# A change to a kernel

A Trainium2 kernel in raw Bass. Each change is traced through the code before it is run; then its result is given, and at the end why.

## The inputs

From the reference program:

~~~python
D_MODEL = 1024
BATCH = 1
SEQ = 256
DEPTH = 4
CHUNK = 64
N_MIXERS = 3
HEAD_DIM = 64
N_HEADS = D_MODEL // HEAD_DIM
FOX_BLOCK = 128
B_LEFT_CHUNKS = 8
REL_CLIP = 128
C_KV_HEADS = N_HEADS // 8
C_GROUP = N_HEADS // C_KV_HEADS
C_WINDOW = 128
C_LEFT_CHUNKS = C_WINDOW // CHUNK - 1
ROPE_THETA = 10000.0
D_FF = 2816
CONV_WIDTH = 3
PLE_DIM = 256
EPS = 1e-6
FORGET_BIAS = 4.0
N_A = (DEPTH + 2) // 3
N_B = (DEPTH + 1) // 3
N_C = DEPTH // 3
kernel_name = "hybrid_streaming_fox_relpos_swa_convffn"
_drawn_inputs = setup_inputs
def setup_inputs(seed: int = 0) -> dict:
    key = jax.random.key(seed)
    ks = jax.random.split(key, 24)
    f32 = jnp.float32
    D = D_MODEL
    nrm = lambda k, shape, s: jax.random.normal(k, shape, f32) * s
    gain = lambda k, shape: 1.0 + 0.05 * jax.random.normal(k, shape, f32)
    c_cols = D + 2 * C_KV_HEADS * HEAD_DIM
    return {
        "x": nrm(ks[0], (BATCH, SEQ, D), 1.0),
        "p": nrm(ks[1], (DEPTH, BATCH, SEQ, PLE_DIM), 1.0),
        "attn_norm": gain(ks[2], (DEPTH, D)),
        "w_in_a": nrm(ks[3], (N_A, D, 3 * D + N_HEADS), D ** -0.5),
        "b_f": FORGET_BIAS + 0.5 * jax.random.normal(ks[4], (N_A, N_HEADS), f32),
        "qn_a": gain(ks[5], (N_A, HEAD_DIM)),
        "kn_a": gain(ks[6], (N_A, HEAD_DIM)),
        "w_in_b": nrm(ks[7], (N_B, D, 3 * D), D ** -0.5),
        "rel_bias": nrm(ks[8], (N_B, 2 * REL_CLIP + 1, N_HEADS), 0.5),
        "qn_b": gain(ks[9], (N_B, HEAD_DIM)),
        "kn_b": gain(ks[10], (N_B, HEAD_DIM)),
        "w_in_c": nrm(ks[11], (N_C, D, c_cols), D ** -0.5),
        "sinks": nrm(ks[12], (N_C, N_HEADS), 0.5),
        "qn_c": gain(ks[13], (N_C, HEAD_DIM)),
        "kn_c": gain(ks[14], (N_C, HEAD_DIM)),
        "w_o": nrm(ks[15], (DEPTH, D, D), D ** -0.5),
        "ffn_norm": gain(ks[16], (DEPTH, D)),
        "w_up": nrm(ks[17], (DEPTH, D, 2 * D_FF), D ** -0.5),
        "conv_w": nrm(ks[18], (DEPTH, CONV_WIDTH, 2 * D_FF), CONV_WIDTH ** -0.5),
        "conv_b": nrm(ks[19], (DEPTH, 2 * D_FF), 0.01),
        "w_down": nrm(ks[20], (DEPTH, D_FF, D), D_FF ** -0.5),
        "ple_norm": gain(ks[21], (DEPTH, D)),
        "w_ple_gate": nrm(ks[22], (DEPTH, D, D), D ** -0.5),
        "w_ple_proj": nrm(ks[23], (DEPTH, PLE_DIM, D), PLE_DIM ** -0.5),
    }
def setup_inputs(seed=0):
    import zlib
    import numpy as np
    out = dict(_drawn_inputs(seed))
    spreads = {}
    factors = {'qn_a': 3.612,
     'kn_a': 4.14,
     'qn_b': 8.0,
     'kn_b': 8.0,
     'sinks': 8.0,
     'qn_c': 8.0,
     'kn_c': 8.0,
     'conv_b': 4.768,
     'ple_norm': 3.917}
    for name, (base, spread) in spreads.items():
        noise = np.random.default_rng([zlib.crc32(name.encode()), seed]).standard_normal(out[name].shape)
        drawn = base * np.exp(spread * noise) if base else spread * noise
        out[name] = __import__('jax').numpy.asarray(drawn.astype(out[name].dtype))
    for name, factor in factors.items():
        out[name] = (out[name] * factor).astype(out[name].dtype)
    return out
~~~

## The kernel

This version passes the check below. Parts that the changes do not touch are left out, as marked.

~~~python
from contextlib import ExitStack
import concourse.bass as bass
from concourse import mybir
import numpy as np
F32 = mybir.dt.float32
F32R = mybir.dt.float32r
ALU = mybir.AluOpType
ACT = mybir.ActivationFunctionType
AX = mybir.AxisListType
P = 128
D = 1024
SEQ = 256
DEPTH = 4
TT = SEQ // P
KC = D // P
HEADS = 16
HD = 64
# ... lines 18 to 26 left out
HALF = UNIT // 2
# ... lines 28 to 30 left out
ROW_UNITS = 4
DOWN_UNITS = FC // 2
DOWN_TAIL = 3
FIRST_IN, FIRST_O, FIRST_PLE, FIRST_UP, FIRST_DOWN, FIRST_GATE = [], [], [], [], [], []
# ... lines 35 to 49 left out
SEQUENCE = {m: [(0, 0), (1, 0), (0, 1), (1, 1)] + [(i, t) for i in range(2, len(b)) for t in range(TT)]
            for m, b in BLOCKS.items()}
FIRST_BLOCK = [sum(len(BLOCKS[m]) for m in MIXER[:i]) for i in range(DEPTH)]
ITEMS = {m: [s for s in SEQUENCE[m] if b[s[0]][0] != "v"] for m, b in BLOCKS.items()}
VS = {m: [s for s in SEQUENCE[m] if "v" in b[s[0]][0]] for m, b in BLOCKS.items()}
FIRST_ITEM = [sum(len(ITEMS[m]) for m in MIXER[:i]) for i in range(DEPTH)]
FIRST_V = [sum(len(VS[m]) for m in MIXER[:i]) for i in range(DEPTH)]
# ... lines 57 to 62 stand in the diff
STEP_PIECES = {FOX: {0: (8, 9), 1: (10, 11), 2: (12,), 3: (13,), 4: (14,), 5: (15,)}, SWA: {0: (3,)}}
STEP_PIECES[REL] = STEP_PIECES[FOX]
ITEMS_AFTER_PIECE = {FOX: {1: (2,), 3: (3,), 6: (4,), 7: (5,)}, SWA: {0: (2,), 1: (3,)}}
# ... lines 66 to 86 left out
class Chain:
    def __init__(self, engine, sem):
        self.engine, self.sem, self.n = engine, sem, 0
    def inc(self, ins):
        ins.then_inc(self.sem, 1)
        self.n += 1
    def wait(self):
        self.engine.wait_ge(self.sem, self.n)
def over_units(engine, first, count, body, peel=False):
# ... lines 96 to 103 left out
        for j in range(RING):
            call(j, i)
    for j in range(turns * RING, count):
# ... lines 107 to 130 stand in the diff
        p_hi = sb("p_hi", [P, 2, SEQ], F32R)
# ... lines 132 to 137 stand in the diff
        nmax = sb("nmax", [P, 2, HEADS])
        den = sb("den", [P, 2, HEADS])
        esink = sb("esink", [P, 2, HEADS])
        bf = sb("bf", [HEADS, 2])
# ... lines 142 to 158 left out
        v_hi = sb("v_hi", [P, TT, D], F32R)
        v_lo = sb("v_lo", [P, TT, D], F32R)
        pT_hi = sb("pT_hi", [P, 2, 2, 3 * P], F32R)
        pT_lo = sb("pT_lo", [P, 2, 2, 3 * P], F32R)
        qn = sb("qn", [P, 3, 512])
        with ExitStack() as only_fox:
            fz = sb("fz", [HEADS, SEQ], F32, only_fox)
            fe = sb("fe", [HEADS, SEQ], F32, only_fox)
            fmin = sb("fmin", [HEADS, SEQ], F32, only_fox)
# ... lines 168 to 180 left out
        sq = tok_row[:, 0:512]
        sc_tok = tok_row[:, 512:512 + 4 * 3 * P].rearrange("p (b n) -> p b n", b=4)
        sc_gain = gain[:, 0:2 * 3 * P].rearrange("p (b n) -> p b n", b=2)
        def sc(m, h):
            slot = h % SC[m]
            return sc_tok[:, slot, :] if slot < 4 else sc_gain[:, slot - 4, :]
        psum = ctx.enter_context(nc.psum_tensor("bank", [P, 8, 512], F32))
        bank = [psum[:, i, :] for i in range(8)]
        acc, aux = bank[:4], bank[4:]
# ... lines 190 to 197 left out
        def in_bank(i, t):
            return acc[2 * t + i] if i < 2 else acc[2 + t] if i == 3 else acc[t]
        def item_bank(m, i):
            if m == SWA and i >= 4:
                return acc[i - 4]
            return aux[i - 2] if 2 <= i < 4 else aux[2 + i % 2]
        def rstd_count(L, i):
            return FIRST_ITEM[L] + RSTD_ORDER[MIXER[L]].index(i) + 1
        def value_bank(pair):
            return aux[2 + pair % 2]
        def pt_bank(h):
            return acc[2 + h % 2]
# ... lines 210 to 212 left out
        o_banks = [acc[0], acc[1], aux[0], aux[1]]
        ple_banks = [aux[2], aux[3], acc[2], acc[3]]
        def row_bank(n, t, b):
            return (o_banks if n % 3 == 1 else acc)[2 * t + b]
        raw_landed = [sem(f"raw_landed{i}") for i in range(RAW)]
# ... lines 218 to 228 stand in the diff
        p_landed = sem("p_landed")
        rel_landed = [sem("rel_landed0"), sem("rel_landed1")]
        stored = [sem("stored0"), sem("stored1")]
        sink_ready = sem("sink_ready")
        wf_hi_ready = sem("wf_hi_ready")
        wf_zero = sem("wf_zero")
        wf_ready = sem("wf_ready")
        zero_ready = sem("zero_ready")
# ... lines 237 to 242 stand in the diff
        hT_ready = sem("hT_ready")
        half_done = sem("half_done")
        tile_done = sem("tile_done")
        in_done = sem("in_done")
        sq_ready = sem("sq_ready")
        hsum_ready = sem("hsum_ready")
        hrstd_ready = sem("hrstd_ready")
        raw_ready = sem("raw_ready")
# ... lines 251 to 256 left out
        v_hi_ready = sem("v_hi_ready")
# ... lines 258 to 260 left out
        f_done = sem("f_done")
        f_z = sem("f_z")
# ... lines 263 to 297 left out
        dve_own = sem("dve_own")
# ... lines 299 to 316 left out
        def item_cols(m, n):
            return item_heads(m, ITEMS[m][n][0]) * HD
# ... lines 319 to 324 left out
        block = ctx.enter_context(nc.Block())
        @block.sync
# ... lines 327 to 337 stand in the diff
            with sp.Fori(1, turns) as i:
                for j in range(RAW):
                    sp.wait_ge(lo_ready, i * RAW + (j - RAW + 1))
                    sp.dma_start(w_raw[:, j, :], weights[i * RAW + j]).then_inc(raw_landed[j], 16)
            for g in range(turns * RAW, 2 * UNITS):
                sp.wait_ge(lo_ready, g - RAW + 1)
                sp.dma_start(w_raw[:, g % RAW, :], weights[g]).then_inc(raw_landed[g % RAW], 16)
            for t in range(TT):
                for b in range(2):
                    c = slice(b * 512, (b + 1) * 512)
                    sp.wait_ge(x_ready, 4 * (3 * DEPTH - 1) + 2 * t + b + 1)
                    sp.dma_start(out[t * P:(t + 1) * P, c], x[:, t, c]).then_inc(stored[t], 16)
            for t in range(TT):
                sp.wait_ge(stored[t], 32)
        @block.scalar
        def _(act):
            own = Chain(act, act_own)
            def split_hi(u, slot, half, first=False, halves=(0, 1)):
                for q in halves:
                    raw, loads = half(q)
                    act.wait_ge(raw_landed[raw], loads * 16)
                    if not first and q == halves[0]:
                        act.wait_ge(unit_used, u - (RING - 1))
                    nc.scalar.activation(w_hi[:, slot, q * HALF:(q + 1) * HALF], w_raw[:, raw, :], ACT.Copy).then_inc(hi_ready, 1)
# ... lines 362 to 371 left out
            def square(n, t):
                for b in range(2):
                    c = slice(b * 512, (b + 1) * 512)
                    if n:
                        act.wait_ge(x_ready, 4 * (n - 1) + 2 * t + b + 1)
                    else:
                        act.wait_ge(x_landed[2 * t + b], 16)
                    ins = nc.scalar.activation(tok[:, t, c], x[:, t, c], ACT.Square, scale=D ** -0.5,
                                               accum_out=ssq[:, t, b:b + 1])
                ins.then_inc(ssq_ready, 1)
            def round_hT(n, t, parts=(0, 1)):
# ... lines 383 to 389 stand in the diff
                                                       ACT.Copy, scale=gain0[:, k:k + 1])
                        ins.then_inc(hT_hi_ready, 1)
                        continue
                    nc.scalar.activation(hT_hi[:, 4 * b:4 * b + 4, t * P:(t + 1) * P],
                                         row_bank(n, t, b)[:, :].rearrange("p (c s) -> p c s", c=4),
                                         ACT.Copy).then_inc(hT_hi_ready, 1)
            def sigmoids(L, t):
                for b in range(2):
                    wait_tile(act, 3 * L + 2, t, b)
                    nc.scalar.activation(tok[:, t, b * 512:(b + 1) * 512], acc[2 * t + b][:, :],
                                         ACT.Sigmoid).then_inc(sg_ready, 1)
            def norm(n, units, before=None, between=None):
# ... lines 402 to 412 left out
                round_hT(n, 0)
# ... lines 414 to 418 left out
                if between:
                    split_next(units[-1])
                    between()
                    round_hT(n, 1)
# ... lines 423 to 438 stand in the diff
                m = MIXER[L]
                item0, v0 = FIRST_ITEM[L], FIRST_V[L]
                def copy_items(*items):
                    for i in items:
# ... lines 443 to 446 left out
                        nc.scalar.activation(hi[:, c:c + k, t * P:(t + 1) * P],
                                             item_bank(m, i)[:, 0:k * P].rearrange("p (c s) -> p c s", c=k),
                                             ACT.Copy, scale=1.0 if m == SWA else item_gain(L, i)).then_inc(qkT_hi_ready, 1)
                def evacuate_item(i):
                    blk, t = ITEMS[m][i]
                    n, cols = item0 + i, item_cols(m, i)
                    src = in_bank(blk, t)
# ... lines 454 to 463 stand in the diff
                                v_hi[:, t, 0:256].rearrange("p (h c d) -> p h c d", c=2, d=HD)[:, :, twice, :],
                                src[:, P:2 * P].rearrange("p (h d) -> p h d", d=HD), ACT.Copy)
                        ins.then_inc(v_hi_ready, 1)
                def evacuate_v(j):
# ... lines 468 to 474 stand in the diff
                    own.wait()
                    own.inc(nc.scalar.activation(fe[:], fe[:], ACT.Exp, scale=-1.0))
                    own.wait()
                    nc.scalar.activation(fe[:], fe[:], ACT.Ln, bias=1.0).then_inc(f_ln, 1)
                def round_cum():
                    act.wait_ge(cum_sum, L // 3 + 1)
                    act.wait_ge(cum_zero, 1)
                    nc.scalar.activation(cum[HD:HD + HEADS, :], fz[:], ACT.Copy)
                    nc.scalar.activation(cum[0:HEADS, :], fz[:], ACT.Copy).then_inc(cum_hi_ready, 1)
# ... lines 484 to 553 left out
                def round_o(pair):
# ... lines 555 to 559 left out
                    for e in range(2):
                        r = slice(e * HD, (e + 1) * HD)
                        ins = nc.scalar.activation(hT_hi[r, pair, :], value_bank(pair)[r, e * SEQ:(e + 1) * SEQ], ACT.Copy)
# ... lines 563 to 650 left out
        def _(dve):
            own = Chain(dve, dve_own)
            def split_lo(u, slot, half, halves=(0, 1)):
                for q in halves:
                    dve.wait_ge(hi_ready, u * 2 + (q + 1))
                    cols = slice(q * HALF, (q + 1) * HALF)
                    nc.vector.tensor_tensor(w_lo[:, slot, cols], w_raw[:, half(q)[0], :], w_hi[:, slot, cols].bitcast(F32),
                                            ALU.subtract).then_inc(lo_ready, 1)
# ... lines 659 to 666 left out
            def add_tile(n, t):
                for b in range(2):
                    c = slice(b * 512, (b + 1) * 512)
                    wait_tile(dve, n - 1, t, b)
                    nc.vector.tensor_tensor(x[:, t, c], x[:, t, c], row_bank(n, t, b)[:, :], ALU.add).then_inc(x_ready, 1)
            def add_gated(L, t):
                for b in range(2):
                    c = slice(b * 512, (b + 1) * 512)
# ... lines 675 to 677 left out
                        dve.wait_ge(pp_second, 2 * (L + 1))
                    own.inc(nc.vector.tensor_tensor(tok[:, t, c], tok[:, t, c], pp[:, t, c], ALU.mult))
                    own.wait()
# ... lines 681 to 693 stand in the diff
                for b in parts:
                    dve.wait_ge(hT_hi_ready, 4 * n + 2 * t + b + 1)
                    if n == 0:
                        for k in range(4 * b, 4 * b + 4):
                            part = (slice(None), k, slice(t * P, (t + 1) * P))
                            ins = nc.vector.scalar_tensor_tensor(hT_lo[part], row_bank(0, t, b)[:, (k - 4 * b) * P:(k - 4 * b + 1) * P],
                                                                 gain0[:, k:k + 1], hT_hi[part].bitcast(F32), ALU.mult, ALU.subtract)
                        ins.then_inc(hT_ready, 1)
                        continue
                    part = (slice(None), slice(4 * b, 4 * b + 4), slice(t * P, (t + 1) * P))
                    nc.vector.tensor_tensor(hT_lo[part], row_bank(n, t, b)[:, :].rearrange("p (c s) -> p c s", c=4),
                                            hT_hi[part].bitcast(F32), ALU.subtract).then_inc(hT_ready, 1)
            def norm(n, units, add, between=None):
# ... lines 707 to 717 left out
                else:
# ... lines 719 to 721 left out
                    rest_hT(n, 0)
                    split_next(units[-2])
                    add(1)
                if between:
                    split_next(units[-1])
                    normalise(n, 1)
                    between()
                    rest_hT(n, 1)
                else:
# ... lines 731 to 751 stand in the diff
                m = MIXER[L]
                item0, v0 = FIRST_ITEM[L], FIRST_V[L]
                def sum_item(i):
                    n, cols = item0 + i, item_cols(m, i)
                    dve.wait_ge(sq_ready, n + 1)
# ... lines 757 to 760 left out
                    nc.vector.reduce_sum(hsum[:, n % 4, 0:cols // HD],
                                         sq[:, 0:cols].rearrange("p (h d) -> p h d", d=HD),
                                         axis=AX.X).then_inc(hsum_ready, 1)
                def turn_item(i):
                    n, cols = item0 + i, item_cols(m, i)
                    blk, t = ITEMS[m][i]
                    heads = cols // HD
                    which = 0 if BLOCKS[m][blk][0] == "q" else 1
                    dve.wait_ge(raw_ready, n + 1)
                    if which:
                        item = qn[:, n % 3, 0:cols].rearrange("p (h d) -> p h d", d=HD)
                        dve.wait_ge(hrstd_ready, rstd_count(L, i))
                        nc.vector.tensor_tensor(item, item, hrstd[:, n % 2, 0:heads].unsqueeze(2).to_broadcast([P, heads, HD]),
                                                ALU.mult).then_inc(qn_scaled, 1)
# ... lines 775 to 779 left out
                    halves = lambda a: a.rearrange("p (h a d) -> p h a d", a=2, d=HD // 2)
                    src, dst, table = halves(qn[:, n % 3, 0:cols]), halves(rope_s[:, i % 2, 0:cols]), rtab[:, which, 1, t, :]
                    for a in range(2):
                        ins = nc.vector.tensor_tensor(dst[:, :, a, :], src[:, :, 1 - a, :],
                                                      table[:, (1 - a) * HD // 2:(2 - a) * HD // 2].unsqueeze(1)
                                                      .to_broadcast([P, heads, HD // 2]), ALU.mult)
                    if i < 4:
                        ins.then_inc(rope_s_ready, 1)
# ... lines 788 to 792 left out
                    own.wait()
                    nc.vector.tensor_tensor(qn[:, n % 3, 0:cols], rope_c[:, 0:cols], rope_s[:, i % 2, 0:cols],
                                            ALU.add).then_inc(qn_ready, 1)
                def rest_items(*items):
                    for i in items:
# ... lines 798 to 802 left out
                        src = item_bank(m, i)[:, 0:k * P].rearrange("p (c s) -> p c s", c=k)
                        if m == SWA:
                            ins = nc.vector.tensor_tensor(lo[part], src, hi[part].bitcast(F32), ALU.subtract)
                        else:
                            ins = nc.vector.scalar_tensor_tensor(lo[part], src, item_gain(L, i), hi[part].bitcast(F32),
                                                                 ALU.mult, ALU.subtract)
                        ins.then_inc(qkT_ready, 1)
                def rest_v(j):
                    blk, t = VS[m][j]
                    kind, c, _ = BLOCKS[m][blk]
                    src = in_bank(blk, t)
# ... lines 814 to 820 stand in the diff
                            ins = nc.vector.tensor_tensor(at(v_lo), src[:, P:2 * P].rearrange("p (h d) -> p h d", d=HD),
                                                          at(v_hi).bitcast(F32), ALU.subtract)
# ... lines 823 to 828 stand in the diff
                    nc.vector.tensor_tensor(fz[:], aux[1][0:HEADS, 0:SEQ], fmin[:], ALU.add).then_inc(f_z, 1)
                def gate_sum():
                    k = L // 3
                    own.inc(nc.vector.tensor_scalar(fmin[:], fz[:], 0.0, None, ALU.min))
                    own.wait()
                    dve.wait_ge(f_ln, k + 1)
                    nc.vector.tensor_tensor_scan(fz[:], fmin[:], fe[:], 0.0, ALU.add, ALU.subtract).then_inc(cum_sum, 1)
                def rest_cum():
                    dve.wait_ge(cum_hi_ready, L // 3 + 1)
                    for r in (HD + CUM_LO, CUM_LO):
                        ins = nc.vector.tensor_tensor(cum[r:r + HEADS, :], fz[:], cum[0:HEADS, :].bitcast(F32), ALU.subtract)
                    ins.then_inc(cum_ready, 1)
# ... lines 841 to 930 left out
                def rest_o(pair):
                    dve.wait_ge(o_hi_ready, PAIRS * L + pair + 1)
                    for e in range(2):
                        r = slice(e * HD, (e + 1) * HD)
                        ins = nc.vector.tensor_tensor(hT_lo[r, pair, :], value_bank(pair)[r, e * SEQ:(e + 1) * SEQ],
# ... lines 936 to 1003 left out
                def up_unit(u, slot, half, k):
# ... lines 1005 to 1009 left out
                    nc.vector.tensor_tensor(both_c[:], up_banks(L, slot)[:, :, 0:SEQ], cross_c[:], ALU.add).then_inc(up_sum, 1)
# ... lines 1011 to 1013 left out
                    for tap in (1, 0):
                        lag = 2 - tap
                        for side, buf in ((0, gate_c), (1, up_c)):
                            if tap == 0:
                                dve.wait_ge(conv_tap, k * 2 + (2 * FC * L + side + 1))
                            ins = nc.vector.scalar_tensor_tensor(
                                buf[:, b, lag:SEQ], both_c[:, side, 0:SEQ - lag],
                                c[:, 4 * side + tap:4 * side + tap + 1], buf[:, b, lag:SEQ], ALU.mult, ALU.add)
                            if tap == 1:
                                ins.then_inc(conv_tap, 1)
                    ins.then_inc(conv_done, 1)
# ... lines 1025 to 1034 left out
                    add_gated(L, 0)
                    add_gated(L, 1)
        @block.gpsimd
# ... lines 1038 to 1044 stand in the diff
            def rsqrt(dst, src, width, done):
                own.inc(nc.gpsimd.tensor_scalar(src, src, EPS, None, ALU.add))
                own.wait()
                nc.gpsimd.tensor_tensor(dst, src, neghalf[:, 0:width], ALU.pow).then_inc(done, 1)
            def norm_rstd(n):
                for t in range(TT):
                    pool.wait_ge(ssq_ready, 2 * n + t + 1)
                    own.inc(nc.gpsimd.tensor_tensor(ssq[:, t, 0:1], ssq[:, t, 0:1], ssq[:, t, 1:2], ALU.add))
                    own.wait()
                    rsqrt(rstd[:, t:t + 1], ssq[:, t, 0:1], 1, rstd_ready)
# ... lines 1055 to 1060 stand in the diff
            pool.dma_start(bf[:], bf_in).then_inc(small_landed, 16)
            nc.gpsimd.memset(wf[:, :, :, HEADS:2 * HEADS].bitcast(F32), 0.0).then_inc(wf_zero, 1)
            nc.gpsimd.memset(cum[:].bitcast(F32), 0.0).then_inc(cum_zero, 1)
            pool.dma_start(small[:], bass.AP(smalls.tensor, 0, [[0, P], [1, S_END]])).then_inc(small_landed, 16)
            pool.wait_ge(small_landed, 48)
            for L in range(DEPTH):
                if MIXER[L] != SWA:
                    nc.gpsimd.tensor_scalar(gainT[:, L, 0:1], gainT[:, L, 0:1], HD ** -0.5 if MIXER[L] == REL else -(HD ** -0.5),
                                            None, ALU.mult).then_inc(gainT_ready, 1)
            own.inc(nc.gpsimd.tensor_scalar(hgain[:, :, 0, :], hgain[:, :, 0, :], HD ** -0.5, None, ALU.mult))
            own.wait()
            for L in range(DEPTH):
                m = MIXER[L]
                item0 = FIRST_ITEM[L]
                if L:
                    pool.wait_ge(unit_used, FIRST_GATE[L - 1])
                    pool.dma_start(p_raw(L), p_in[L]).then_inc(p_landed, 16)
# ... lines 1078 to 1084 left out
                if m == SWA:
# ... lines 1086 to 1092 left out
                    own.wait()
                def item_rstd(i):
                    n, heads = item0 + i, item_heads(m, ITEMS[m][i][0])
                    blk, t = ITEMS[m][i]
# ... lines 1097 to 1107 left out
                def turn_item(i):
                    n, heads = item0 + i, item_heads(m, ITEMS[m][i][0])
                    blk, t = ITEMS[m][i]
                    which = 0 if BLOCKS[m][blk][0] == "q" else 1
                    cols = heads * HD
# ... lines 1113 to 1143 left out
                else:
                    for i in range(len(ITEMS[m])):
                        if i == 1 and L == 0:
                            pool.dma_start(consts[:], consts_in).then_inc(consts_landed, 16)
                        if i == 4 and L == 0:
                            pool.dma_start(conv_sb[:], conv).then_inc(conv_landed, 16)
# ... lines 1150 to 1171 left out
                def up_unit(u, slot, half, k):
                    b = slot % 2
                    pool.wait_ge(silu_done, k + (FC * L + 1))
                    nc.gpsimd.tensor_tensor(gate_c[:, b, :], gate_c[:, b, :], up_c[:, b, :], ALU.mult).then_inc(prod_done, 1)
                    pool.wait_ge(gT_hi_ready, k + (FC * L + 1))
                    nc.gpsimd.tensor_tensor(gT_lo[:, k, :], gate_c[:, b, :], gT_hi[:, k, :].bitcast(F32), ALU.subtract).then_inc(gT_ready, 1)
# ... lines 1178 to 1182 left out
        def _(pe):
            def three(out_ap, l_hi, l_lo, r_hi, r_lo, start, stop):
                nc.tensor.matmul(out_ap, l_hi, r_hi, start=start, stop=False, skip_group_check=True)
                nc.tensor.matmul(out_ap, l_hi, r_lo, start=False, stop=False, skip_group_check=True)
# ... lines 1187 to 1197 stand in the diff
                ts = slice(t * P, (t + 1) * P)
                for j in chunks:
                    c = 2 * k + j
                    for l, ws in ((left_hi, (w_hi, w_lo)), (left_lo, (w_hi,))):
                        for w in ws:
                            for b in range(2):
                                col = j * D + b * 512
                                last = nc.tensor.matmul(
# ... lines 1206 to 1209 left out
            def last_rows_unit(first, k, count, t, left_hi, left_lo, banks):
                slot = (first + k) % RING
                ts = slice(t * P, (t + 1) * P)
                for b in range(2):
                    for j in range(2):
                        c = 2 * k + j
                        for l, w in ((left_hi, w_hi), (left_hi, w_lo), (left_lo, w_hi)):
                            col = j * D + b * 512
                            last = nc.tensor.matmul(banks[2 * t + b][:, :], l[:, c, ts], w[:, slot, col:col + 512], start=False,
                                                    stop=(j == 1 and l is left_lo), skip_group_check=True)
                    if b == 0:
                        last.then_inc(half_done, 1)
                return last
            def wait_unit(u):
                pe.wait_ge(lo_ready, u * 2 + 2)
            def second_pass(first, ks, count, left_hi, left_lo, next_norm):
                for k in ks:
                    if k == ks[-1] and next_norm is not None:
# ... lines 1228 to 1234 stand in the diff
                item0 = FIRST_ITEM[L]
                n0 = 3 * L
                def in_unit(i, g, u, t):
                    kind, _, units = BLOCKS[m][i]
                    width = 256 if kind == "kv" else 512
                    chunks = KC // units
                    ts = slice(t * P, (t + 1) * P)
                    for c in range(chunks):
# ... lines 1243 to 1248 left out
                        last = three(in_bank(i, t)[:, 0:width], hT_hi[:, k, ts], hT_lo[:, k, ts],
                                     w_hi[:, u % RING, col], w_lo[:, u % RING, col], k == 0, k == KC - 1)
                    return last
                def transpose_items(*items):
                    for i in items:
                        n = item0 + i
                        pe.wait_ge(qn_ready, n + 1)
                        if m == SWA and i >= 4:
                            pe.wait_ge(sq_ready, n + 1)
                        elif i >= 4:
                            pe.wait_ge(qkT_ready, item0 + (i - 3 if i < 6 else i - 1))
                        elif m == FOX and i == 3:
                            pe.wait_ge(f_z, L // 3 + 1)
# ... lines 1262 to 1268 stand in the diff
                    for j, (i, g) in enumerate(pair_units):
                        u = FIRST_IN[L] + j
                        if t == 0:
                            if j == (len(pair_units) - 1 if L else 2):
                                transpose_tok(n0, 1)
                        last = in_unit(i, g, u, t)
                        ends = g == BLOCKS[m][i][2] - 1
                        if t == 0 and ends:
                            last.then_inc(in_done, 1)
                        if t == 1:
                            last.then_inc(unit_used, 1)
# ... lines 1280 to 1285 stand in the diff
                        for part in (hT_hi, hT_lo):
                            last = nc.tensor.matmul(aux[1][0:3 * HEADS, 0:SEQ], wf[:, k3, k, :], part[:, k, :],
                                                    start=k == 0 and part is hT_hi, stop=k == KC - 1 and part is hT_lo,
                                                    skip_group_check=True)
                    last.then_inc(f_done, 1)
                transpose_items(1)
                todo = pieces(m)
                def piece(j):
                    i, g, t = todo[j]
                    u = FIRST_IN[L] + len(pair_units) + j // 2
                    if g == 0:
                        if m == SWA:
                            pe.wait_ge(sq_ready, item0 + t + 1)
                            pe.wait_ge(v_ready, FIRST_V[L] + 1)
                        elif i < 4:
                            pe.wait_ge(sq_ready, item0 + (0 if i == 2 else 2) + t + 1)
                        elif i == 4:
                            pe.wait_ge(sq_ready, item0 + 4 + t + 1)
                        else:
                            pe.wait_ge(v_ready, FIRST_V[L] + t + 1)
                    last = in_unit(i, g, u, t)
                    if t == 1:
                        last.then_inc(unit_used, 1)
                    elif g == BLOCKS[m][i][2] - 1:
                        last.then_inc(in_done, 1)
# ... lines 1311 to 1316 left out
                def score_pair(pair):
# ... lines 1318 to 1325 left out
                    halves = [slice(0, HD), slice(HD, P)]
                    for qb in range(2):
                        keys = P if qb == 0 else SEQ
                        cols = slice(qb * SEQ, qb * SEQ + keys)
                        ts = slice(qb * P, (qb + 1) * P)
                        for left, right in ((qT_hi, kT_hi), (qT_hi, kT_lo), (qT_lo, kT_hi)):
                            for e, r in enumerate(halves):
                                last = nc.tensor.matmul(aux[e][:, cols], left[r, pair, ts], right[r, kp, 0:keys],
                                                        start=left is qT_hi and right is kT_hi,
                                                        stop=m != FOX and left is qT_lo, skip_group_check=True)
                                if qb == 1 and m != FOX and left is qT_lo:
                                    last.then_inc(s_done, 1)
                        if m == FOX:
                            for e, r in enumerate(halves):
                                h = 2 * pair + e
                                last = nc.tensor.matmul(aux[e][:, cols], sel[r, h:h + 1].to_broadcast([HD, P]), cum[r, 0:keys],
                                                        start=False, stop=True, skip_group_check=True)
                                if qb == 1:
                                    last.then_inc(s_done, 1)
                def transpose_p(h):
                    g = HEADS * L + h
                    pe.wait_ge(pn_ready, 2 * g + 2)
                    if h == 0:
                        pe.wait_ge(sq_ready, item0 + (4 if m == SWA else 8))
                        pe.wait_ge(v_ready, FIRST_V[L] + (2 if m == SWA else 0))
# ... lines 1351 to 1357 stand in the diff
                    if pair in (0, 4):
                        pe.wait_ge(v_ready, FIRST_V[L] + (2 if m == SWA or pair == 0 else 4))
# ... lines 1360 to 1365 left out
                    for kc, ps, dst in ((0, slice(0, SEQ), both), (1, slice(SEQ, 3 * P), both[:, :, P:SEQ])):
                        last = three(dst, v_hi[:, kc, vc:vc + P], v_lo[:, kc, vc:vc + P],
                                     pT_hi[:, pair % 2, :, ps], pT_lo[:, pair % 2, :, ps], kc == 0, kc == TT - 1)
                    last.then_inc(pv_done, 1)
                def o_piece(k, t):
                    wait_unit(FIRST_O[L] + k)
                    if k == 0 and t == 0:
                        if m == SWA:
                            pe.wait_ge(sq_ready, item0 + 6)
# ... lines 1375 to 1380 left out
                    last = rows(FIRST_O[L], k, ROW_UNITS, t, hT_hi, hT_lo, o_banks)
                    if t == 1:
                        last.then_inc(unit_used, 1)
                    elif k == ROW_UNITS - 1:
                        last.then_inc(tile_done, 1)
# ... lines 1386 to 1414 left out
                def up_unit(u, slot, half, k):
# ... lines 1416 to 1419 left out
                    for sides in ((0,), (1,)) if first_unit else ((0, 1),):
                        for c in range(KC):
# ... lines 1422 to 1427 left out
                            for side in sides:
                                last = nc.tensor.matmul(up_banks(L, slot)[:, side, 0:SEQ], w_lo[:, *at(side)], hT_hi[:, c, :],
# ... lines 1430 to 1435 left out
                for k in range(head):
                    wait_unit(FIRST_DOWN[L] + k)
                    pe.wait_ge(gT_ready, FC * L + 2 * k + 2)
                    for t in range(TT):
                        last = rows_unit(FIRST_DOWN[L], k, DOWN_UNITS, t, gT_hi, gT_lo, acc)
                    last.then_inc(unit_used, 1)
                for k in tail:
# ... lines 1443 to 1445 left out
                    last = rows(FIRST_DOWN[L], k, DOWN_UNITS, 0, gT_hi, gT_lo, acc)
# ... lines 1447 to 1449 left out
                for k in range(ROW_UNITS):
# ... lines 1451 to 1454 left out
                    last = rows(FIRST_GATE[L], k, ROW_UNITS, 0, hT_hi, hT_lo, acc)
# ... lines 1456 to 1490 left out
def kernel(**inputs):
# ... lines 1492 to 1495 left out
    for L, m in enumerate(MIXER):
        w_in = a["w_in_" + "abc"[m]][L // 3]
        w_in = w_in[:, :3 * D] if m == FOX else w_in
# ... lines 1499 to 1501 left out
    heads = [np.stack([a[f"qn_{'abc'[m]}"][L // 3], a[f"kn_{'abc'[m]}"][L // 3]]) for L, m in enumerate(MIXER)]
    taps = np.concatenate([a["conv_w"], a["conv_b"][:, None]], 1)
    taps = taps.reshape(DEPTH, 4, 2, FC, P).transpose(4, 0, 3, 2, 1).reshape(P, DEPTH, FC, 8)
# ... lines 1505 to 1521 stand in the diff
    arrays = {k: np.ascontiguousarray(val) for k, val in arrays.items()}
    args = {k: nc.dram_tensor(k, val.shape, F32, kind="ExternalInput").ap() for k, val in arrays.items()}
    out = nc.dram_tensor("out", (SEQ, D), F32, kind="ExternalOutput").ap()
    trunk(nc, out=out, **args)
    r = run_bass_kernel_spmd(nc, [arrays], core_ids=[0])
    return r.results[0]["out"].reshape(1, SEQ, D)
~~~

## The check

Each version is built for the chip and then run in the instruction-level simulator with its race detector on. The run must end, and the outputs must be finite and agree with the reference within bounds. A version can fail by a data race, a semaphore race, a deadlock, NaN or inf, wrong values, a read of memory that it has not written, or a refusal by the build. The simulator fills memory that was never written with NaN and refuses most reads of bytes that still belong to an earlier tile.

## Change 1, to the kernel above

~~~diff
--- before.py
+++ after.py
@@ -57,6 +57,7 @@
 C_MASKF, C_MASKW, C_MASKB, C_SEL, C_COS, C_SIN, C_END = np.cumsum([0, SEQ, SEQ, 64, HEADS, 64, 128]).tolist()
 S_GAIN, S_SINK, S_END = np.cumsum([0, DEPTH * 2 * HD, HEADS]).tolist()
 CUM_LO = 32
+X_AT = KC + P + 8
 PAIRS = HEADS // 2
 LAG = {FOX: 1, REL: 1, SWA: 2}
 EARLY_PIECES = {FOX: 8, REL: 8, SWA: 3}
@@ -107,24 +108,24 @@
         call(j, None)
 def half_of(u):
     return lambda q: ((2 * u + q) % RAW, (2 * u + q) // RAW + 1)
-def trunk(nc, weights, x_in, p_in, gains, gain0_in, smalls, gainT_in, bf_in, conv, wf_in, rel_in, ident_in, consts_in, out):
+def trunk(nc, weights, first_ins, p_in, gains, smalls, gainT_in, bf_in, conv, wf_in, rel_in, consts_in, out):
     with ExitStack() as ctx:
         sb = lambda name, shape, dt=F32, c=ctx: c.enter_context(nc.sbuf_tensor(name, shape, dt))
         sem = lambda name: ctx.enter_context(nc.semaphore(name))
         w_raw = sb("w_raw", [P, RAW, HALF])
         w_hi = sb("w_hi", [P, RING, UNIT], F32R)
         w_lo = sb("w_lo", [P, RING, UNIT], F32R)
-        x = sb("x", [P, TT, D])
+        first_in = sb("first_in", [P, X_AT + TT * D])
+        gain0, ident = first_in[:, 0:KC], first_in[:, KC:KC + P]
+        x = first_in[:, X_AT:X_AT + TT * D].rearrange("p (t d) -> p t d", t=TT)
         tok = sb("tok", [P, TT, D])
         hT = sb("hT", [P, KC, 2, SEQ], F32R)
         hT_hi, hT_lo = hT[:, :, 0, :], hT[:, :, 1, :]
         gain = sb("gain", [P, D])
-        ident = sb("ident", [P, P])
         consts = sb("consts", [P, C_END])
         small = sb("small", [P, S_END])
         nsink = sb("nsink", [P, HEADS])
         gainT = sb("gainT", [P, DEPTH, 2])
-        gain0 = sb("gain0", [P, KC])
         conv_sb = sb("conv_sb", [P, DEPTH, FC, 8])
         wf = sb("wf", [P, 2, KC, 3 * HEADS], F32R)
         wf_hi, wf_lo = wf[:, :, :, 0:HEADS], wf[:, :, :, 2 * HEADS:3 * HEADS]
@@ -132,6 +133,7 @@
         p_lo = sb("p_lo", [P, 2, SEQ], F32R)
         ssq = sb("ssq", [P, TT, 2])
         rstd = sb("rstd", [P, TT])
+        rstd_sq = sb("rstd_sq", [P, TT])
         hsum = sb("hsum", [P, 4, 8])
         hrstd = sb("hrstd", [P, 2, 8])
         neghalf = sb("neghalf", [P, 8])
@@ -218,11 +220,9 @@
         hi_ready = sem("hi_ready")
         lo_ready = sem("lo_ready")
         unit_used = sem("unit_used")
-        ident_landed = sem("ident_landed")
         consts_landed = sem("consts_landed")
         small_landed = sem("small_landed")
         x_landed = [sem(f"x_landed{i}") for i in range(4)]
-        gain0_landed = sem("gain0_landed")
         gain_landed = sem("gain_landed")
         wf_landed = sem("wf_landed")
         conv_landed = sem("conv_landed")
@@ -237,6 +237,8 @@
         x_ready = sem("x_ready")
         ssq_ready = sem("ssq_ready")
         rstd_ready = sem("rstd_ready")
+        rstd_sq_ready = sem("rstd_sq_ready")
+        rows_ready = sem("rows_ready")
         tok_ready = sem("tok_ready")
         tr_done = sem("tr_done")
         hT_hi_ready = sem("hT_hi_ready")
@@ -327,11 +329,8 @@
         def _(sp):
             for t in range(TT):
                 for b in range(2):
-                    c = slice(b * 512, (b + 1) * 512)
-                    sp.dma_start(x[:, t, c], x_in[t * P:(t + 1) * P, c]).then_inc(x_landed[2 * t + b], 16)
-                if t == 0:
-                    sp.dma_start(ident[:], ident_in).then_inc(ident_landed, 16)
-                    sp.dma_start(gain0[:], gain0_in).then_inc(gain0_landed, 16)
+                    c = slice(X_AT * (t or b) + t * D + b * 512, X_AT + t * D + (b + 1) * 512)
+                    sp.dma_start(first_in[:, c], first_ins[:, c]).then_inc(x_landed[2 * t + b], 16)
                 for g in range(t * 2, t * 2 + 2):
                     sp.dma_start(w_raw[:, g, :], weights[g]).then_inc(raw_landed[g], 16)
             turns = 2 * UNITS // RAW
@@ -383,7 +382,6 @@
                 for b in parts:
                     act.wait_ge(tr_done, 4 * n + 2 * t + b + 1)
                     if n == 0:
-                        act.wait_ge(gain0_landed, 16)
                         for k in range(4 * b, 4 * b + 4):
                             ins = nc.scalar.activation(hT_hi[:, k, t * P:(t + 1) * P],
                                                        row_bank(0, t, b)[:, (k - 4 * b) * P:(k - 4 * b + 1) * P],
@@ -423,16 +421,16 @@
                 else:
                     split_next(units[-1])
                     round_hT(n, 1)
+            for b in range(2):
+                round_hT(0, 0, parts=(b,))
+                split_hi(0, 0, half_of(0), first=True, halves=(b,))
+            split_hi(1, 1, half_of(1), first=True, halves=(0,))
             square(0, 0)
-            for b in range(2):
-                split_hi(0, 0, half_of(0), first=True, halves=(b,))
-                round_hT(0, 0, parts=(b,))
-            split_hi(1, 1, half_of(1), first=True)
+            split_hi(1, 1, half_of(1), first=True, halves=(1,))
+            split_hi(2, 2, half_of(2), first=True)
             square(0, 1)
-            split_hi(2, 2, half_of(2), first=True)
-            split_hi(3, 3, half_of(3), first=True, halves=(0,))
             round_hT(0, 1)
-            split_hi(3, 3, half_of(3), first=True, halves=(1,))
+            split_hi(3, 3, half_of(3), first=True)
             act.wait_ge(wf_landed, 16)
             nc.scalar.activation(wf_hi, wf_raw[:], ACT.Copy).then_inc(wf_hi_ready, 1)
             for L in range(DEPTH):
@@ -454,10 +452,14 @@
                     wait_block(act, L, blk, t)
                     if n >= 3:
                         act.wait_ge(qk_tr, n - 2)
-                    nc.scalar.activation(qn[:, n % 3, 0:cols], src[:, 0:cols], ACT.Copy).then_inc(raw_ready, 1)
+                    if L == 0:
+                        act.wait_ge(rstd_sq_ready, t + 1)
+                    nc.scalar.activation(qn[:, n % 3, 0:cols], src[:, 0:cols], ACT.Copy,
+                                         scale=1.0 if L else rstd[:, t:t + 1]).then_inc(raw_ready, 1)
                     if n:
                         act.wait_ge(hsum_ready, n)
-                    nc.scalar.activation(sq[:, 0:cols], src[:, 0:cols], ACT.Square, scale=HD ** -0.5).then_inc(sq_ready, 1)
+                    nc.scalar.activation(sq[:, 0:cols], src[:, 0:cols], ACT.Square,
+                                         scale=HD ** -0.5 if L else rstd_sq[:, t:t + 1]).then_inc(sq_ready, 1)
                     if BLOCKS[m][blk][0] == "kv":
                         for twice in range(2):
                             ins = nc.scalar.activation(
@@ -468,7 +470,8 @@
                     blk, t = VS[m][j]
                     c = BLOCKS[m][blk][1]
                     wait_block(act, L, blk, t)
-                    nc.scalar.activation(v_hi[:, t, c * 512:(c + 1) * 512], in_bank(blk, t)[:, :], ACT.Copy).then_inc(v_hi_ready, 1)
+                    nc.scalar.activation(v_hi[:, t, c * 512:(c + 1) * 512], in_bank(blk, t)[:, :], ACT.Copy,
+                                         scale=1.0 if L else rstd[:, t:t + 1]).then_inc(v_hi_ready, 1)
                 def gate_logs():
                     act.wait_ge(f_z, L // 3 + 1)
                     own.inc(nc.scalar.activation(fe[:], fz[:], ACT.Abs))
@@ -681,13 +684,9 @@
                     nc.vector.tensor_tensor(x[:, t, c], x[:, t, c], tok[:, t, c], ALU.add).then_inc(x_ready, 1)
             def normalise(n, t):
                 dve.wait_ge(rstd_ready, 2 * n + t + 1)
-                if n:
-                    dve.wait_ge(gain_landed, 16 * n)
+                dve.wait_ge(gain_landed, 16 * n)
                 for b in range(2):
                     c = slice(b * 512, (b + 1) * 512)
-                    if n == 0:
-                        nc.vector.tensor_scalar(tok[:, t, c], x[:, t, c], rstd[:, t:t + 1], None, ALU.mult).then_inc(tok_ready, 1)
-                        continue
                     nc.vector.scalar_tensor_tensor(tok[:, t, c], x[:, t, c], rstd[:, t:t + 1], gain[:, c],
                                                    ALU.mult, ALU.mult).then_inc(tok_ready, 1)
             def rest_hT(n, t, parts=(0, 1)):
@@ -731,21 +730,13 @@
                     normalise(n, 1)
                     split_next(units[-1])
                     rest_hT(n, 1)
-            dve.wait_ge(x_landed[0], 16)
-            dve.wait_ge(x_landed[1], 16)
-            normalise(0, 0)
-            dve.wait_ge(gain0_landed, 16)
             for b in range(2):
+                rest_hT(0, 0, parts=(b,))
                 split_lo(0, 0, half_of(0), halves=(b,))
-                rest_hT(0, 0, parts=(b,))
             split_lo(1, 1, half_of(1))
-            dve.wait_ge(x_landed[2], 16)
-            dve.wait_ge(x_landed[3], 16)
-            normalise(0, 1)
             split_lo(2, 2, half_of(2))
-            split_lo(3, 3, half_of(3), halves=(0,))
             rest_hT(0, 1)
-            split_lo(3, 3, half_of(3), halves=(1,))
+            split_lo(3, 3, half_of(3))
             dve.wait_ge(wf_hi_ready, 1)
             nc.vector.tensor_tensor(wf_lo, wf_raw[:], wf_hi.bitcast(F32), ALU.subtract).then_inc(wf_ready, 1)
             for L in range(DEPTH):
@@ -814,7 +805,11 @@
                     dve.wait_ge(v_hi_ready, v0 + j + 1)
                     if kind == "v":
                         cols = slice(c * 512, (c + 1) * 512)
-                        ins = nc.vector.tensor_tensor(v_lo[:, t, cols], src[:, :], v_hi[:, t, cols].bitcast(F32), ALU.subtract)
+                        if L == 0:
+                            ins = nc.vector.scalar_tensor_tensor(v_lo[:, t, cols], src[:, :], rstd[:, t:t + 1],
+                                                                 v_hi[:, t, cols].bitcast(F32), ALU.mult, ALU.subtract)
+                        else:
+                            ins = nc.vector.tensor_tensor(v_lo[:, t, cols], src[:, :], v_hi[:, t, cols].bitcast(F32), ALU.subtract)
                     else:
                         for twice in range(2):
                             at = lambda a: a[:, t, 0:256].rearrange("p (h c d) -> p h c d", c=2, d=HD)[:, :, twice, :]
@@ -823,6 +818,18 @@
                     ins.then_inc(v_ready, 1)
                 def gate_in():
                     k = L // 3
+                    if L == 0:
+                        dve.wait_ge(rows_ready, 1)
+                        own.inc(nc.vector.tensor_copy(fe[:], aux[1][0:HEADS, SEQ:2 * SEQ]))
+                        dve.wait_ge(f_done, 1)
+                        own.inc(nc.vector.tensor_scalar(fmin[:], aux[1][2 * HEADS:3 * HEADS, 0:SEQ], 0.0, None, ALU.add))
+                        own.wait()
+                        own.inc(nc.vector.tensor_tensor(fz[:], aux[1][0:HEADS, 0:SEQ], fmin[:], ALU.add))
+                        own.wait()
+                        own.inc(nc.vector.tensor_tensor(fmin[:], fz[:], fe[:], ALU.mult))
+                        own.wait()
+                        nc.vector.tensor_scalar(fz[:], fmin[:], bf[:, 0:1], None, ALU.add).then_inc(f_z, 1)
+                        return
                     dve.wait_ge(f_done, k + 1)
                     own.inc(nc.vector.tensor_scalar(fmin[:], aux[1][2 * HEADS:3 * HEADS, 0:SEQ], bf[:, k:k + 1], None, ALU.add))
                     own.wait()
@@ -1038,7 +1045,8 @@
         def _(pool):
             own = Chain(pool, pool_own)
             def load_gain(n):
-                pool.wait_ge(tok_ready, 4 * n)
+                if n > 1:
+                    pool.wait_ge(tok_ready, 4 * (n - 1))
                 pool.dma_start(gain[:], bass.AP(gains.tensor, n * D, [[0, P], [1, D]])).then_inc(gain_landed, 16)
             def load_bias(pair):
                 pool.dma_start(rel[:, pair % 2, :, :], rel_in[:, 2 * pair:2 * pair + 2, :]).then_inc(rel_landed[pair % 2], 16)
@@ -1055,6 +1063,9 @@
             own.inc(nc.gpsimd.memset(neghalf[:], -0.5))
             own.wait()
             norm_rstd(0)
+            for t in range(TT):
+                pool.wait_ge(rstd_ready, t + 1)
+                nc.gpsimd.tensor_scalar(rstd_sq[:, t:t + 1], rstd[:, t:t + 1], HD ** -0.5, 1.0, ALU.mult, ALU.mult).then_inc(rstd_sq_ready, 1)
             pool.dma_start(p_raw(0), p_in[0]).then_inc(p_landed, 16)
             pool.dma_start(wf_raw[:], wf_in).then_inc(wf_landed, 16)
             pool.dma_start(gainT[:], gainT_in).then_inc(small_landed, 16)
@@ -1187,11 +1198,14 @@
                 return nc.tensor.matmul(out_ap, l_lo, r_hi, start=False, stop=stop, skip_group_check=True)
             def transpose_tok(n, t):
                 for b in range(2):
-                    pe.wait_ge(tok_ready, 4 * n + 2 * t + b + 1)
+                    if n:
+                        pe.wait_ge(tok_ready, 4 * (n - 1) + 2 * t + b + 1)
+                    else:
+                        pe.wait_ge(x_landed[2 * t + b], 16)
                     for c in range(4):
                         k = 4 * b + c
                         last = nc.tensor.transpose(row_bank(n, t, b)[:, c * P:(c + 1) * P],
-                                                   tok[:, t, k * P:(k + 1) * P], ident[:])
+                                                   (tok if n else x)[:, t, k * P:(k + 1) * P], ident)
                     last.then_inc(tr_done, 1)
             def rows_unit(first, k, count, t, left_hi, left_lo, banks, chunks=(0, 1)):
                 slot = (first + k) % RING
@@ -1228,7 +1242,6 @@
                         transpose_tok(next_norm, 0)
                     rows = last_rows_unit if k == ks[-1] else rows_unit
                     rows(first, k, count, 1, left_hi, left_lo, acc).then_inc(unit_used, 1)
-            pe.wait_ge(ident_landed, 16)
             transpose_tok(0, 0)
             for L in range(DEPTH):
                 m = MIXER[L]
@@ -1262,7 +1275,7 @@
                         elif n and i < 2:
                             pe.wait_ge(qkT_ready, item0)
                         for c in range(item_place(m, i)[3]):
-                            last = nc.tensor.transpose(item_bank(m, i)[:, c * P:(c + 1) * P], qn[:, n % 3, c * P:(c + 1) * P], ident[:])
+                            last = nc.tensor.transpose(item_bank(m, i)[:, c * P:(c + 1) * P], qn[:, n % 3, c * P:(c + 1) * P], ident)
                         last.then_inc(qk_tr, 1)
                 pair_units = [(i, g) for i in range(2) for g in range(BLOCKS[m][i][2])]
                 for t in range(TT):
@@ -1280,6 +1293,12 @@
                 transpose_items(0)
                 if m == FOX:
                     k3 = L // 3
+                    if L == 0:
+                        pe.wait_ge(rstd_ready, TT)
+                        for t in range(TT):
+                            last = nc.tensor.transpose(aux[1][0:HEADS, SEQ + t * P:SEQ + (t + 1) * P],
+                                                       rstd[:, t:t + 1].to_broadcast([P, HEADS]), ident)
+                        last.then_inc(rows_ready, 1)
                     pe.wait_ge(wf_zero, 1)
                     pe.wait_ge(wf_ready, 1)
                     for k in range(KC):
@@ -1351,7 +1370,7 @@
                     if h >= 2:
                         pe.wait_ge(pt_ready, g - 1)
                     for c in range(3):
-                        last = nc.tensor.transpose(pt_bank(h)[:, c * P:(c + 1) * P], sc(m, h)[:, c * P:(c + 1) * P], ident[:])
+                        last = nc.tensor.transpose(pt_bank(h)[:, c * P:(c + 1) * P], sc(m, h)[:, c * P:(c + 1) * P], ident)
                     last.then_inc(pt_done, 1)
                 def values(pair):
                     pe.wait_ge(pt_ready, HEADS * L + 2 * pair + 2)
@@ -1505,17 +1524,16 @@
     dist = np.clip(P + np.arange(P)[:, None] - np.arange(SEQ)[None, :], -P, P) + P
     arrays = {
         "weights": np.stack(units).reshape(UNITS, P, 2, HALF).transpose(0, 2, 1, 3).reshape(2 * UNITS, P, HALF),
-        "x_in": a["x"][0],
+        "first_ins": np.concatenate([a["attn_norm"][0].reshape(KC, P).T, np.eye(P, dtype=np.float32), np.zeros((P, 8), np.float32),
+                                     a["x"][0].reshape(TT, P, D).transpose(1, 0, 2).reshape(P, TT * D)], 1),
         "p_in": a["p"][:, 0].reshape(DEPTH, SEQ, 2, P).transpose(0, 3, 2, 1),
         "gains": np.stack([a[k][L] for L in range(DEPTH) for k in ("attn_norm", "ffn_norm", "ple_norm")]),
-        "gain0_in": a["attn_norm"][0].reshape(KC, P).T,
         "smalls": np.concatenate([np.stack(heads).ravel(), a["sinks"].ravel()]),
         "gainT_in": np.tile(np.stack(heads).transpose(2, 0, 1), (2, 1, 1)),
         "bf_in": a["b_f"].T,
         "conv": taps,
         "wf_in": a["w_in_a"][:, :, 3 * D:].reshape(2, KC, P, HEADS).transpose(2, 0, 1, 3),
         "rel_in": a["rel_bias"][0][dist].transpose(0, 2, 1),
-        "ident_in": np.eye(P, dtype=np.float32),
         "consts_in": constants(),
     }
     nc = bacc.Bacc("TRN2", target_bir_lowering=False, num_devices=1)
~~~

### Trace

1. The diff, in order.
 - `X_AT = KC + P + 8` = 144 is new. `first_in` [P, 2192] replaces `x`, `ident` and `gain0`, which become views.
 - `rstd_sq` [P, 2] is new. Semaphores `ident_landed` and `gain0_landed` go; `rstd_sq_ready` and `rows_ready` come.
 - SP loads `first_in` in four slices.
 - ACT drops one gain0 wait, reorders its prologue, and scales the layer 0 evacuations by `rstd` or `rstd_sq`.
 - DVE drops `normalise(0, ·)`, so `tok_ready` loses four counts. `rest_v` multiplies by `rstd`, and `gate_in` gets a layer 0 form.
 - Pool: `load_gain` uses a shifted count, and a loop writes `rstd_sq`.
 - PE transposes `x` for norm 0 and puts rows of `rstd` into `aux[1]` columns 256:512.
 - The host builds `first_ins`.

2. Do the four loads cover `first_in`? t=0,b=0 gives 0:656. t=0,b=1 gives 144+512 = 656:1168. t=1,b=0 gives 144+1024 = 1168:1680. t=1,b=1 gives 1680:2192. There is no gap or overlap. The host array is 8+128+8+2048 = 2192 wide, with x arranged as token partition, tile, feature. `gain0` at 0:8 and `ident` at 8:136 both arrive with `x_landed[0]`.

3. Who orders the removed gain0 and ident waits? PE does `pe.wait_ge(x_landed[2 * t + b], 16)`, first with index 0, so `ident` is in place before the first transpose. ACT reads `gain0` after `tr_done` >= 1, which follows that wait. DVE reads it after `hT_hi_ready`. Both are closed transitively.

4. Can the new prologue deadlock? SP prefills raw chunks 0 to 3, and chunk g then needs `lo_ready` >= g-3.
 - ACT runs: round b0 (`tr_done` 1), split chunk 0, round b1, chunk 1, chunk 2, square(0,0), chunk 3, then chunks 4 and 5.
 - Chunk 4 needs `lo_ready` 1 and chunk 5 needs 2. DVE gives them after rest b0/lo 0 and rest b1/lo 1.
 - ACT's `round_hT(0, 1)` needs `tr_done` 3 and 4. PE issues those transposes at j == 2 of t = 0, after units 0 and 1, which need `lo_ready` 4 at most.
 - DVE gives 4 after `split_lo(1, ...)`, and `split_lo(2, ...)` needs `hi_ready` 6, issued before `round_hT(0, 1)`.
 No cycle shows.

5. Are `rstd` and `rstd_sq` written before they are read? Pool's `norm_rstd(0)` raises `rstd_ready` to 2. The new loop waits t+1, multiplies by 0.125 and raises `rstd_sq_ready` to 1 and then 2. ACT waits `rstd_sq_ready` t+1 in `evacuate_item`, and that wait also covers `rstd`. The first four sequence entries include both token tiles, so later V evacuations on the in-order ACT queue are covered. DVE's `rest_v` comes after `v_hi_ready`. The squared value is (z·rstd/8)², the same mean as before. Closed.

6. Do the `tok_ready` counts agree? Norm 1 now makes counts 1 to 4. `transpose_tok` waits 4(n-1)+2t+b+1, so 1 for n=1, t=0, b=0, and 44 for n=11, t=1, b=1. `load_gain(2)` waits 4, which is all of norm 1's gain reads; `load_gain(11)` waits 40. `load_gain(1)` has no earlier gain-multiply reader. Its call site, and with it any order against `sc_gain`, is left out; the old count 4 belonged to norm 0 and did not cover softmax either.

7. Does DVE's later write of `x` overtake `square(0, ·)`? Squares lead to `ssq_ready`, Pool, `rstd_sq_ready`, ACT evacuations, attention and `tile_done`, so `add_tile(1, ·)` is ordered behind them. `rstd` is first overwritten by `norm_rstd(1)`, which waits for squares of the updated x. Closed.

8. Is the row transpose legal? `rstd[:, t:t + 1].to_broadcast([P, HEADS])` is [128, 16] from SBUF against a [128, 128] identity. The output is [16, 128] in PSUM, columns 256:384 and 384:512 of `aux[1]`. Partitions, dtype and bank size fit.

9. Do the gate matmuls destroy those rows? They write `aux[1][0:48, 0:256]`, the first with start set. The Trainium skill's PSUM page says the start clears written bits over the bank and quadrants, not data. The rstd values stay, and nothing accumulates on them. The values survive.

10. Is the bank shared safely in time? PE does:
 `last.then_inc(rows_ready, 1)`, then `pe.wait_ge(wf_zero, 1)`, `pe.wait_ge(wf_ready, 1)`, then 16 matmuls into `aux[1][0:3 * HEADS, 0:SEQ]`.
 DVE does:
 `dve.wait_ge(rows_ready, 1)`, then `tensor_copy(fe[:], aux[1][0:HEADS, SEQ:2 * SEQ])`, then `dve.wait_ge(f_done, 1)`.
 `wf_ready` was raised in DVE's prologue, before this copy, and `wf_zero` is a Pool memset. Neither tells PE that the copy is finished. The `f_done` wait stands after the copy, so it does not hold the copy until the matmuls end.

11. Does disjointness of columns excuse it? The copy reads partitions 0:16 and the matmuls write partitions 0:48, so quadrant 0 of one bank is common. The Trainium skill's PSUM page says a TensorE write and a VectorE read in one bank and quadrant at once collide even at disjoint columns, and that ordering must be by bank and quadrant. The old `gate_in` first touched the bank after `f_done`, so this overlap is new.

12. Could another wait order them? If DVE's call to `gate_in` followed `rest_items` for item 1, the chain through `qk_tr` would put the copy after the matmuls, since PE issues `transpose_items(1)` later. The DVE call site is left out. The printed block has its own `rows_ready` wait and nothing stronger.

13. Is the rest of `gate_in` right? `own.wait()` stands between fmin, fz and fmin writes; `fe` is read before `f_z` releases ACT. The value is (hi + lo)·rstd + bias, as needed. PE's item 3 transpose into `aux[1]` waits `f_z`, after all reads.

14. The weights, counts and scaling hold up. The one unclosed place is the DVE copy from `aux[1]` against PE's gate matmuls in the same bank and quadrant, ordered by no printed line. The forecast is a reported PSUM bank conflict early in layer 0. The doubt left is the hidden call order on DVE.

Verdict before the run: it fails with a data race (chance of passing: 27 in 100).

### Result

The version failed with a data race.

~~~text
PsumBankConflict: PSUM bank conflict (core 0): DVE READ(bank) and the earlier PE WRITE(bank) both use PSUM bank 5, partitions 0-31, and nothing orders them: the earlier instruction is PE instruction #134 and engine DVE is only synchronized with PE instructions through #118.
Prior Instruction I-7538 :  PE Matmult out=[dt.float32@bank_set+2560:[[4096, 48], [1, 256]]] in=[dt.float32r@hT_set+3840:[[4096, 128], [1, 256]], dt.float32r@wf_set+336:[[768, 128], [1, 48]]] start_tensor_calc=False stop_tensor_calc=True tile_size=(128, 64) tile_position=(0, 0)  update:S[f_done]++1
Current Instruction I-3344 : DVE TensorCopy wait:S[rows_ready]>=1 out=[dt.float32@fe_set:[[256, 16], [1, 256]]] in=[dt.float32@bank_set+2816:[[4096, 16], [1, 256]]]  update:S[dve_own]++1
~~~

## Trying a fix

Steps 10 and 11 already found this. The message's DVE `TensorCopy` behind `rows_ready` reads bank 5, which is `aux[1]`, and the unordered PE #134 is the last gate matmul, which updates `f_done`; DVE is synchronized with PE only through #118. A repair must keep copy and matmuls apart. Moving `f_done` above the copy does so without making PE wait.

~~~diff
--- before.py
+++ after.py
@@ -821,6 +821,6 @@
                     if L == 0:
                         dve.wait_ge(rows_ready, 1)
+                        dve.wait_ge(f_done, 1)
                         own.inc(nc.vector.tensor_copy(fe[:], aux[1][0:HEADS, SEQ:2 * SEQ]))
-                        dve.wait_ge(f_done, 1)
                         own.inc(nc.vector.tensor_scalar(fmin[:], aux[1][2 * HEADS:3 * HEADS, 0:SEQ], 0.0, None, ALU.add))
                         own.wait()
~~~

PE raises `f_done` on its last gate matmul, so the copy follows every gate write to `aux[1]`. The rows in columns 256:512 keep their data, since a start clears bits only. The next printed PE write to that bank waits for `f_z`, raised after the copy. DVE already waited for `f_done` in this call, so no new cycle appears. The remaining risk is a second fault hidden behind this early stop, such as the shifted `load_gain` wait. Chance of passing: 77 in 100.

The patched version passed the check.

The pass confirms that holding the copy until `f_done` clears the reported conflict and that no further fault shows in the simulator; the patched version was not run on a chip. The patch cures the fault. It gives up the overlap of the copy with the gate matmuls and keeps the rest of the change. The wait on `rows_ready` is now redundant, because PE issues the row transposes before the matmul that raises `f_done`.

## Why change 1 failed

The deciding rule comes from the Trainium skill's PSUM page: two engines must not use one bank and quadrant at once, disjoint columns included. Before the change, `gate_in` first read the bank after `f_done`, which kept DVE out until the gate matmuls had ended. A chip is at risk too: an overlap raises `PSUM_COLLISION` and mostly gives the reader wrong data (not run).

The trace in hindsight. The forecast of the trace was right, and by the real cause; steps 10 and 11 decided it.

Step 14 says "The one unclosed place", but there were two: step 6 also left `load_gain(1)` against `sc_gain` open, its call site being left out. The other recounted figures hold, among them 2192 columns, 16 matmuls and waits of 44 and 40.

Step 12 rested on the left-out call to `gate_in`. The message settles that doubt, since no hidden order reached the last gate matmul. The patched version keeps the changed `load_gain`, so the simulator accepts that order.

To carry over. When a change parks extra data in unused columns of a PSUM bank and gives its reader a separate semaphore, check that the read is ordered against every other engine's access to that bank and quadrant, including matmuls issued after the signal.
